# A change to a kernel

A Trainium2 kernel in raw Bass. Each change is traced through the code before it is run; then its result is given, and at the end why.

## The inputs

From the reference program:

~~~python
D_MODEL = 1024
BATCH = 1
SEQ = 512
DEPTH = 1
MIX_WIDTH = D_MODEL
MOBA_WIDTH = MIX_WIDTH // 2
MOBA_HEAD_DIM = 64
MOBA_HEADS = MOBA_WIDTH // MOBA_HEAD_DIM
MOBA_BLOCK = 256
MOBA_TOPK = 3
QUERY_CHUNK = 128
GDN_WIDTH = MIX_WIDTH - MOBA_WIDTH
GDN_HEAD_DIM = 128
GDN_HEADS = GDN_WIDTH // GDN_HEAD_DIM
GDN_CONV = 4
GDN_CHUNK = 64
IN_SPLITS = (MOBA_WIDTH,) * 4 + (GDN_WIDTH,) * 4 + (GDN_HEADS, GDN_HEADS)
IN_WIDTH = sum(IN_SPLITS)
RMS_EPS = 1e-6
NEG_INF = -1e30
CHUNK = 64
EPS = 1e-6
LRU_WIDTH = D_MODEL
LRU_HEADS = 8
LRU_HEAD_DIM = LRU_WIDTH // LRU_HEADS
LRU_CONV = 4
LRU_C = 8.0
CONV_WIDTH = D_MODEL
CONV_GROUPS = 8
CONV_K = 3
N_BRANCHES = 2
IN_COLS = 2 * LRU_WIDTH + 3 * CONV_WIDTH + N_BRANCHES * D_MODEL
PEER_HEADS = 8
PEER_NKEYS = 128
PEER_N = PEER_NKEYS * PEER_NKEYS
PEER_DKEY = 256
PEER_HALF = PEER_DKEY // 2
PEER_TOPK = 16
PEER_BLOCK = 128
_drawn_inputs = setup_inputs
def setup_inputs(seed=0):
    out = dict(first_inputs(seed))
    for name, value in second_inputs(seed + 1).items():
        if name != "x":
            out[name + "_2"] = value
    return out
def setup_inputs(seed=0):
    import zlib
    import numpy as np
    out = dict(_drawn_inputs(seed))
    spreads = {}
    factors = {'norm1_g_2': 2.831,
     'conv_a_b_2': 15.427,
     'b_a_2': 64.0,
     'b_x_2': 64.0,
     'norm2_g_2': 26.392,
     'final_g_2': 8.077}
    for name, (base, spread) in spreads.items():
        noise = np.random.default_rng([zlib.crc32(name.encode()), seed]).standard_normal(out[name].shape)
        drawn = base * np.exp(spread * noise) if base else spread * noise
        out[name] = __import__('jax').numpy.asarray(drawn.astype(out[name].dtype))
    for name, factor in factors.items():
        out[name] = (out[name] * factor).astype(out[name].dtype)
    return out
~~~

## The kernel

This version passes the check below. Parts that the changes do not touch are left out, as marked.

~~~python
from contextlib import ExitStack
from itertools import groupby
import concourse.bass as bass
from concourse import mybir
F32 = mybir.dt.float32
F32R = mybir.dt.float32r
BF16 = mybir.dt.bfloat16
U32 = mybir.dt.uint32
ALU = mybir.AluOpType
ACT = mybir.ActivationFunctionType
AX_X = mybir.AxisListType.X
P = 128
T = 512
TT = T // P
D = 1024
DC = D // P
# ... lines 17 to 22 left out
Z_FROM = 24
DP0 = 12
G_HEADS = 4
G_CONV = 4
BA = 2 * G_HEADS
LEVELS = 7
SEC = 256
L_HEADS = 8
PEER_HEADS, NKEYS, TOPK = 8, 128, 16
EXPERT_TILES = NKEYS
EARLY = 24
DENSE = T - P
LAST = TT - 1
SLOTS = 5
GROUPS = 2 * PEER_HEADS
COLS, _at = {}, 0
for _name, _n in (("norm_pre", 8), ("norm1", 8), ("norm2", 8), ("conv", 48), ("conv_a", 32),
                  ("conv_a_b", 8), ("b_a", 8), ("b_x", 8), ("conv_b", 24), ("lam", 8)):
    COLS[_name] = (_at, _n)
# ... lines 42 to 44 left out
class Chain:
    def __init__(self, eng, sem, i=None, per=0, done=0):
        self.eng, self.sem, self.i, self.per, self.n, self.done = eng, sem, i, per, 0, done
    def value(self):
        return self.done + self.n if self.i is None else self.i * self.per + (self.done + self.n)
    def add(self, ins):
        self.n += 1
        ins.then_inc(self.sem, 1)
    def wait(self):
        self.eng.wait_ge(self.sem, self.value())
    def __call__(self, ins):
        self.add(ins)
        self.wait()
    def end(self):
        assert self.i is None or self.n == self.per, (self.n, self.per)
def after(count):
    return count + 1
class Kit:
    def __init__(self, nc, ctx):
        self.nc, self.ctx, self.used, self.over = nc, ctx, [], []
    def sb(self, name, shape, dt=F32, ctx=None, side=None):
        return (ctx or self.ctx).enter_context(self.nc.sbuf_tensor(name, shape, dt, side=side))
    def sem(self, name):
        self.used.append(self.nc.alloc_semaphore(name=name))
        return self.used[-1]
    def credit(self):
        engines = (self.nc.sync, self.nc.scalar, self.nc.vector, self.nc.tensor)
        for n, sem in enumerate(self.used):
# ... lines 73 to 76 left out
        for _, group in groupby(enumerate(self.over), lambda at: at[1].num - at[0]):
            nums = [sem.num for _, sem in group]
            self.nc.gpsimd.sem_clear(range(nums[0], nums[-1] + 1))
        for sem in self.over:
# ... lines 81 to 83 left out
        self.over, self.used = self.over + self.used, []
    def sems(self, name, n):
        return [self.sem(f"{name}{i}") for i in range(n)]
def refined_rsqrt(chain, dve, out, root, square_sum, tmp, scale):
    chain(dve.tensor_scalar(square_sum, square_sum, scale, EPS, ALU.mult, ALU.add))
    chain(dve.reciprocal(out, root))
    chain(dve.tensor_tensor(tmp, out, out, ALU.mult))
    chain(dve.tensor_tensor(tmp, tmp, square_sum, ALU.mult))
# ... lines 92 to 99 stand in the diff
        k, stat = self.k, self.stat
        for t in range(TT):
            if x_in is not None:
                act.wait_ge(x_in[t], 16)
            act.activation(self.xs[t], k.xh[:, t, :], ACT.Square, accum_out=stat[:, t:t + 1]).then_inc(self.sq, 1)
        act.wait_ge(self.sq, TT)
        act.activation(stat[:, TT:2 * TT], stat[:, 0:TT], ACT.Sqrt, scale=1.0 / D, bias=k.eps[:, 0:1]).then_inc(self.root, 1)
# ... lines 107 to 119 stand in the diff
            dve.tensor_scalar(self.xs[t], k.xh[:, t, :], stat[:, 2 * TT + t:2 * TT + t + 1], None, ALU.mult
                              ).then_inc(self.scaled, 1)
    def lows(self, dve):
        k = self.k
        hi, lo = self.out
        for c in range(DC):
            dve.wait_ge(self.his, c + 1)
            dve.scalar_tensor_tensor(out=lo[:, c, :], in0=k.ps[c][:, :], scalar=k.cols[:, self.w0 + c:self.w0 + c + 1],
                                     in1=hi[:, c, :].bitcast(F32), op0=ALU.mult, op1=ALU.subtract).then_inc(self.los, 1)
    def tensor(self, pe):
        k = self.k
        for t in range(TT):
            pe.wait_ge(self.scaled, t + 1)
            for c in range(DC):
                mm = pe.transpose(k.ps[c][:, t * P:(t + 1) * P], self.xs[t][:, c * P:(c + 1) * P], k.ident[:, :])
                if t == TT - 1:
# ... lines 136 to 141 stand in the diff
    w_dram = io["w_in"][0].rearrange("(c p) n -> p c n", p=P)
    w0, n_ch = COLS["conv"][0], 3 * G_HEADS
    per, sections = SEC // P, 2
# ... lines 145 to 147 left out
    with ExitStack() as st:
        raw = [k.sb(f"p_raw{b}", [P, DC, SEC], ctx=st) for b in range(sections)]
        whi = [k.sb(f"p_whi{b}", [P, DC, SEC], F32R, ctx=st) for b in range(sections)]
        wlo = [k.sb(f"p_wlo{b}", [P, DC, SEC], F32R, ctx=st) for b in range(sections)]
# ... lines 152 to 154 left out
        bias = k.sb("p_bias", [P, 2, G_HEADS], ctx=st)
        z = k.sb("p_z", [P, 3, TT, G_HEADS], ctx=st)
        acc, sq, root = ([k.sb(f"p_{n}{b}", [P, T], ctx=st) for b in range(2)] for n in ("acc", "sq", "root"))
        raw_in, w_hi, w_lo = (k.sems(f"p_{n}", sections) for n in ("raw_in", "w_hi", "w_lo"))
        product, kept = k.sems("p_product", step), k.sems("p_kept", step)
        acc_done, silu_done, squared, summed, rooted, unit = (
            k.sems(f"p_{n}", 2) for n in ("acc_done", "silu_done", "squared", "summed", "rooted", "unit"))
        vec, w8_split, w8_product, ba_kept, bias_in, z_made, z_act, decay_rate, gates_done, masks = (
            k.sem(f"p_{n}") for n in ("vec", "w8_split", "w8_product", "ba_kept", "bias_in", "z_made", "z_act",
                                      "decay_rate", "gates_done", "masks"))
# ... lines 165 to 172 left out
        stat = k.sb("p_stat", [P, 4 * TT], ctx=st)
        rows = [k.sb(f"rows{n}", [P, P], ctx=st) for n in range(2)]
# ... lines 175 to 179 left out
        rows_in, other_rows_in, w8_in, ident_zero, ident_done, row_made, values_set, rows_turned, cols_done = (
            k.sem(n) for n in ("rows_in", "other_rows_in", "w8_in", "ident_zero", "ident_done", "row_made", "values_set", "rows_turned", "cols_done"))
# ... lines 182 to 192 left out
        norm = NormAndTurn(nc, k, "p_norm", src, "norm_pre", [late[:, t, :] for t in range(TT)], stat)
# ... lines 194 to 294 left out
                def high(i, b):
                    act.wait_ge(raw_in[b], after(i * 16 + 16))
                    act.activation(whi[b][:, :, :], raw[b][:, :, :], ACT.Copy).then_inc(w_hi[b], 1)
# ... lines 298 to 366 left out
                def low(i, b):
                    dve.wait_ge(w_hi[b], after(i + 1))
                    dve.tensor_tensor(wlo[b][:, :, :], raw[b][:, :, :], whi[b][:, :, :].bitcast(F32),
                                      ALU.subtract).then_inc(w_lo[b], 1)
# ... lines 371 to 437 left out
    hi, lo = xt
# ... lines 439 to 443 left out
        whi, wlo = ([k.sb(f"a_{n}{b}", [P, DC, P], F32R, ctx=st) for b in range(2)] for n in ("whi", "wlo"))
        raw_in, w_hi, w_lo = (k.sems(f"a_{n}", 2) for n in ("raw_in", "w_hi", "w_lo"))
# ... lines 446 to 454 left out
        stat = k.sb("a_stat", [P, 4, 4 * TT], ctx=st)
# ... lines 456 to 462 left out
        pair_ready, scored, logits_made, max_neg, exped, turned, kept_t, weighted, normed, vec = (
            k.sem(f"a_{n}") for n in ("pair_ready", "scored", "logits_made", "max_neg", "exped", "turned", "kept_t",
                                      "weighted", "normed", "vec"))
# ... lines 466 to 496 left out
                def turn(i, n):
                    p, b, qt = steps[n]
                    pe.wait_ge(exped, after(i * n_steps + n + 1))
                    pe.wait_ge(kept_t, before(i, n, 2))
                    for kt in range(qt + 1):
                        mm = pe.transpose(k.ps[2 + n % 2][:, kt * P:(kt + 1) * P], probs[:, n % 3, kt * P:(kt + 1) * P], k.ident[:, :])
                    mm.then_inc(turned, 1)
# ... lines 504 to 554 left out
                def low(j):
                    dve.wait_ge(w_hi[j % 2], after(j // 2 + 1))
                    dve.tensor_tensor(wlo[j % 2][:, :, :], raw[j % 2][:, :, :], whi[j % 2][:, :, :].bitcast(F32), ALU.subtract
                                      ).then_inc(w_lo[j % 2], 1)
# ... lines 559 to 590 left out
                def high(j):
                    if j >= 2:
                        act.wait_ge(raw_in[j % 2], after(j // 2 * 16))
                        act.wait_ge(z_product, after(j - 1))
                    act.activation(whi[j % 2][:, :, :], raw[j % 2][:, :, :], ACT.Copy).then_inc(w_hi[j % 2], 1)
# ... lines 596 to 615 left out
def delta_prepare(nc, k, qkv, gates, kept):
    beta, g = gates
    H = G_HEADS
    heads = lambda ap: ap.rearrange("p (h n) -> p h n", h=H)
    with ExitStack() as st:
        two = lambda name: [k.sb(f"d_{name}{a}", [P, H, P], ctx=st) for a in range(2)]
        qst, kst, vst, dec, at, m, mt, x, tmp = (two(n) for n in ("q", "k", "v", "dec", "at", "m", "mt", "x", "tmp"))
# ... lines 623 to 631 left out
        with nc.Block() as block:
# ... lines 633 to 730 left out
            def _(pe):
                with pe.Fori(0, TT // 2) as i:
# ... lines 733 to 769 left out
                    for lv in range(1, LEVELS):
# ... lines 771 to 777 left out
                        for a in range(2):
# ... lines 779 to 784 left out
                            for h in range(H):
                                if lv < last:
# ... lines 787 to 793 stand in the diff
    o = mixed[:, :, half:D]
    heads = lambda ap: ap.rearrange("p (h n) -> p h n", h=H)
    order = (4, 5, 0, 1, 2, 3)
    with ExitStack() as st:
        late_w = [[k.sb(f"o1_{n}{c}", [P, D], F32R, ctx=st) for n in ("whi", "wlo")] for c in range(2, DC)]
        S = k.sb("s_S", [P, H, P], ctx=st)
# ... lines 800 to 802 left out
        stat = k.sb("m_stat", [P, 4, TT * H], ctx=st)
        norm_w = k.sb("m_norm_w", [P, 1], ctx=st)
        m32 = k.sb("m_m32", [P, 4, T], ctx=st)
# ... lines 806 to 809 left out
        raw = [*(flat(x_raw[:, n, :, :]) for n in range(5)), last_raw[:, :], *(flat(x_raw[:, n, :, :]) for n in range(5, 7))]
        first_w = [[k.sb(f"o1_{n}{c}", [P, D], F32R, ctx=st) for n in ("whi", "wlo")] for c in range(2)]
# ... lines 812 to 828 stand in the diff
        k.begin()
        with nc.Block() as block:
            @block.sync
            def _(sp):
                for c in range(6):
                    sp.dma_start(raw[c], io["w_out"][0, c * P:(c + 1) * P, :]).then_inc(raw_in[c], 16)
# ... lines 835 to 846 left out
            def _(pe):
# ... lines 848 to 906 left out
                def part(c, n):
                    t, f = n // 2, slice(n % 2 * T, n % 2 * T + T)
                    for x, w in ((hi, whi), (hi, wlo), (lo, whi)):
                        mm = pe.matmul(k.ps[n][:, :], x[:, c, t * P:(t + 1) * P], w[c][:, f],
                                       start=(c == 0 and x is hi and w is whi), stop=(c == DC - 1 and x is lo))
                    if c == DC - 1:
                        mm.then_inc(closed, 1)
# ... lines 914 to 927 left out
                pe.wait_ge(s["w_lo"], DC)
                for n in range(2 * LAST):
                    for c in (6, 7):
                        part(c, n)
                pe.wait_ge(s["m32_d"], 4)
# ... lines 933 to 938 stand in the diff
                    dve.wait_ge(s["sq_done"], t + 1)
                    dve.tensor_reduce(stat[:, 0, t * H:(t + 1) * H], sq[:, t, :, :], AX_X, ALU.add).then_inc(s["summed"], 1)
                dve.memset(S[:, :, :], 0.0).then_inc(s_done, 1)
                dve.tensor_scalar(neg[:, :, :], kept["rates"][:, :, 0, :], -1.0, None, ALU.mult).then_inc(neg_done, 1)
# ... lines 943 to 979 left out
                        dve.tensor_scalar(v, v, stat[:, 2, t * H + h:t * H + h + 1], None, ALU.mult).then_inc(s["scaled"], 1)
                dve.wait_ge(s["w_in"], 16)
                dve.wait_ge(s["lo_done"], 4)
                def gate(c):
                    dve.wait_ge(s["turned_d"], c - 3)
                    dve.wait_ge(s["silu_d"], c - 3)
                    dve.scalar_tensor_tensor(out=m32[:, c % 4, :], in0=k.ps[6 + c % 2][:, :], scalar=norm_w[:, 0:1],
                                             in1=z_proj[:, c, :], op0=ALU.mult, op1=ALU.mult).then_inc(s["m32_d"], 1)
                def low(c):
                    dve.wait_ge(s["hi_d"], c - 3)
                    dve.tensor_tensor(lo[:, c, :], m32[:, c % 4, :], hi[:, c, :].bitcast(F32), ALU.subtract).then_inc(s["lo_d"], 1)
                for c in (4, 6):
                    gate(c)
                    gate(c + 1)
                    low(c)
# ... lines 995 to 1001 stand in the diff
                    dve.wait_ge(post_rooted, t + 1)
                    refined_rsqrt(chain, dve, inverse, root, square_sum, tmp, 1.0 / D)
                    for n in range(2 * t, 2 * t + 2):
                        f = slice(n % 2 * T, n % 2 * T + T)
                        if n >= 2:
                            dve.wait_ge(total, n - 1)
                        dve.scalar_tensor_tensor(out=normed[n % 2], in0=k.ps[n][:, :], scalar=inverse,
# ... lines 1009 to 1014 stand in the diff
                    pool.wait_ge(s["copied"], c + 1)
                    pool.wait_ge(s["silu_a"], c + 1)
                    pool.tensor_tensor(m32[:, c % 4, :], m32[:, c % 4, :], z_proj[:, c, :], ALU.mult).then_inc(s["m32_done"], 1)
                def low(c):
                    pool.wait_ge(s["hi_done"], c + 1)
                    pool.tensor_tensor(lo[:, c, :], m32[:, c % 4, :], hi[:, c, :].bitcast(F32), ALU.subtract).then_inc(s["lo_done"], 1)
# ... lines 1021 to 1024 left out
                    pool.tensor_tensor(wlo[c], raw[c], whi[c].bitcast(F32), ALU.subtract).then_inc(s["w_lo"], 1)
# ... lines 1026 to 1036 left out
            def _(act):
# ... lines 1038 to 1045 left out
                def high(c):
                    act.wait_ge(s["m32_done"], c + 1)
                    act.activation(hi[:, c, :], m32[:, c % 4, :], ACT.Copy).then_inc(s["hi_done"], 1)
# ... lines 1049 to 1089 left out
                act.wait_ge(s["summed"], TT)
                act.activation(stat[:, 1, :], stat[:, 0, :], ACT.Sqrt, scale=1.0 / P, bias=k.eps[:, 0:1]).then_inc(s["rooted"], 1)
                for c in range(4, DC):
# ... lines 1093 to 1103 stand in the diff
                        if n >= 2:
                            act.wait_ge(half_squared, n - 1)
                        act.activation(junk[n % 2], k.ps[n][:, :], ACT.Square,
                                       accum_out=halves[:, t, n % 2:n % 2 + 1]).then_inc(half_squared, 1)
                    act.wait_ge(sums_done, t + 1)
# ... lines 1109 to 1127 stand in the diff
            def _(sp):
                for c in range(2, DC):
# ... lines 1130 to 1176 stand in the diff
def mixers(nc, k, io, src, out, raw, split_to, out_raw):
    hi, lo = src
# ... lines 1179 to 1181 left out
    with ExitStack() as st:
        whi, wlo = split_to
        w_gate = k.sb("x_w_gate", [P, 2, P], ctx=st)
        work = k.sb("x_work", [P, 15, T], ctx=st)
        xc, r, ig, tau, den, e, a, mult, h, ge, vb, cv, yb, sa, sb_ = (work[:, n, :] for n in range(15))
        rate = k.sb("x_rate", [P, 4, L_HEADS], ctx=st)
        raw_in, w_hi, w_lo, product = (k.sems(f"x_{n}", 7) for n in ("raw_in", "w_hi", "w_lo", "product"))
        names = ("gate_in", "rate_act", "rate_done", "xc_done", "r_ready", "i_ready", "r_done", "i_done", "tau_done",
                 "sqrt_in", "mult_done", "vb_kept", "ge_done", "sa_done", "sb_done", "m_done", "hi_done", "lo_done", "vec", "cv_done", "bb_done", "out_hi")
        s = {n: k.sem(f"x_{n}") for n in names}
        lam0, nl = COLS["lam"]
        col = lambda name, i, j=0, per=L_HEADS: k.cols[:, bass.ds(i + (COLS[name][0] + j * per), 1)]
# ... lines 1194 to 1201 stand in the diff
                def load(i, first):
                    for n in range(7):
                        if not first:
                            sp.wait_ge(w_lo[n], after(i))
                            sp.dma_start(raw[n][:, :, :], w_dram[:, :, bass.ds(i * P + W_COLUMNS[n] * D, P)]).then_inc(raw_in[n], 16)
# ... lines 1207 to 1219 left out
            def _(dve):
                def split(i, n, first=False):
                    if not first:
                        dve.wait_ge(raw_in[n], after(i * 16))
                        dve.wait_ge(product[n], after(i))
# ... lines 1225 to 1231 stand in the diff
                    split(0, n, True)
                order = Chain(dve, s["rate_done"], done=1)
# ... lines 1234 to 1319 left out
            def _(pe):
# ... lines 1321 to 1329 left out
                def sections(i, first=False):
# ... lines 1331 to 1344 left out
                    section(i, GA)
                    pe.wait_ge(s["sa_done"], after(i))
# ... lines 1347 to 1353 stand in the diff
            @block.scalar
            def _(act):
                act.activation(rate[:, 3, :], k.cols[:, lam0:lam0 + nl], ACT.Abs).then_inc(s["rate_act"], 1)
                act.wait_ge(s["rate_act"], after(1))
                act.activation(rate[:, 0, :], rate[:, 3, :], ACT.Exp, scale=-1.0).then_inc(s["rate_act"], 1)
                norm.highs(act)
                act.wait_ge(s["rate_done"], after(4 + 1 + 2 * (ATANH_TERMS - 2) + 5))
                with act.Fori(0, L_HEADS) as i:
# ... lines 1362 to 1371 left out
                    act.activation(mult[:, :], den[:, :], ACT.Sqrt, scale=-1.0).then_inc(s["mult_done"], 1)
# ... lines 1373 to 1375 left out
                    act.activation(sa[:, :], k.ps[5][:, :], ACT.Sigmoid).then_inc(s["sa_done"], 1)
                    act.wait_ge(product[MB], after(i + 1))
# ... lines 1378 to 1384 stand in the diff
    w_dram = io["peer_wq_2"][0].rearrange("(c p) n -> p c n", p=P)
    steps = 4
    per = GROUPS // steps
    heads = H // steps
    sections = 2 * steps
# ... lines 1390 to 1397 stand in the diff
        rest = k.sb("k_rest", [P, TT * per, NKEYS], ctx=st)
        top = k.sb("k_top", [P, TT * per, K], ctx=st)
# ... lines 1400 to 1405 left out
        total = k.sb("k_total", [P, 2, steps, pairs], ctx=st)
        pos = k.sb("k_pos", [P, pairs, K], U32, ctx=st)
        part = k.sb("k_part", [P, 2, pairs, K], U32, ctx=st)
# ... lines 1409 to 1424 left out
        raw_in, w_hi, w_lo = k.sems("k_raw_in", 2), k.sems("k_w_hi", 4), k.sems("k_w_lo", 4)
# ... lines 1426 to 1431 left out
        def low(eng, sec):
            b = sec % 4
            eng.wait_ge(w_hi[b], after(sec // 4 + 1))
            eng.tensor_tensor(wlo[b][:, :, :], raw[sec % 2][:, :, :], whi[b][:, :, :].bitcast(F32), ALU.subtract
                              ).then_inc(w_lo[b], 1)
# ... lines 1437 to 1444 stand in the diff
                for sec in range(sections):
                    if sec >= 2:
                        sp.wait_ge(w_lo[(sec - 2) % 4], after((sec - 2) // 4 + 1))
                        sp.dma_start(raw[sec % 2][:, :, :], w_dram[:, :, sec * SEC:(sec + 1) * SEC]).then_inc(raw_in[sec % 2], 16)
                    if sec == 1:
                        sp.dma_start(sc[1][:, :, :], keys).then_inc(s["keys_in"], 16)
                        sp.dma_start(residual, k.xh[:, :, :]).then_inc(s["residual_out"], 16)
# ... lines 1452 to 1474 left out
            def _(pe):
# ... lines 1476 to 1486 left out
                def scores(i, n):
                    pe.wait_ge(q_kept[n], after(i + 1))
                    for t in range(TT):
# ... lines 1490 to 1496 stand in the diff
                for g in range(GROUPS):
                    mm = pe.transpose(k.ps[4 + g // 4][:, g % 4 * P:(g % 4 + 1) * P], sc[1][:, g, :], k.ident[:, :])
                    if g % 4 == 3:
                        mm.then_inc(s["keys_turned"], 1)
                def turn(e):
                    if e >= EARLY:
                        return
                    pe.wait_ge(u_in[e % 2], after(16 * (e // 2 + 1)))
                    if e:
                        pe.wait_ge(u_copied, after(4 * e))
                    for c in range(DC):
                        mm = pe.transpose(k.ps[c // 4][:, c % 4 * P:(c % 4 + 1) * P], u_raw[e % 2][:, c * P:(c + 1) * P],
                                          k.ident[:, :])
                    mm.then_inc(u_turned, 1)
# ... lines 1511 to 1544 left out
            def _(act):
                def high(sec):
                    b = sec % 4
                    if sec >= 2:
                        act.wait_ge(raw_in[sec % 2], after(16 * (sec // 2)))
                    if sec >= 4:
                        act.wait_ge(product[2 * (sec % 2) + 1], after(sec // 2 - 1))
                    act.activation(whi[b][:, :, :], raw[sec % 2][:, :, :], ACT.Copy).then_inc(w_hi[b], 1)
                def copy(e):
# ... lines 1554 to 1558 left out
                    else:
                        act.wait_ge(w_lo[3], after(2))
                    if e >= 4:
                        act.wait_ge(u_product, after(e - 3))
                    for f in range(2):
# ... lines 1564 to 1570 stand in the diff
                    act.wait_ge(s["keys_turned"], after(n + 1))
                    act.activation(kt[:, 4 * n:4 * n + 4, :].rearrange("p g n -> p (g n)"), k.ps[4 + n][:, :], ACT.Copy
# ... lines 1573 to 1608 left out
            def _(pool):
                for sec in range(4, sections):
                    low(pool, sec)
                for e in range(EARLY):
                    pool.wait_ge(u_copied, after(4 * (e + 1)))
                    pool.tensor_tensor(u_lo[e % 4], u_turn[e % 2], u_hi[e % 4].bitcast(F32), ALU.subtract).then_inc(u_low, 1)
# ... lines 1615 to 1627 stand in the diff
                for i in range(steps):
# ... lines 1629 to 1704 left out
                dve.tensor_copy(by_step(rows["weight"][:, :]), of_last(2)).then_inc(rows_done, 1)
# ... lines 1706 to 1714 left out
PER = 4
TOK_TILE = 4
# ... lines 1717 to 1725 left out
    hi, lo = src
# ... lines 1727 to 1736 left out
        raw = [k.xh[:, 2 + b, :] for b in range(2)]
# ... lines 1738 to 1762 left out
        def ahead(n, u, by=1):
# ... lines 1764 to 1778 left out
        rest, gain = k.sb("v_residual", [P, TT, D], ctx=st), rows["slots"][PER]
# ... lines 1780 to 1783 left out
        acted, weighed, summed = (k.sem(f"v_{n}") for n in ("acted", "weighed", "summed"))
        v_rounds = EXPERT_TILES // PER
        tiles_at = lambda at, n: spread[:, at:at + DC * n, :].rearrange("p (t a) n -> p t (a n)", t=n)
        y, junk = tiles_at(0, TT), tiles_at(DC * TT, 2)
        stat = k.sb("v_stat", [P, 4, TT], ctx=st)
# ... lines 1789 to 1791 left out
        gain_in, res_in, closed, added, squared, rooted, vec, done, stored = (
            k.sem(f"v_{n}") for n in ("gain_in", "res_in", "closed", "added", "squared", "rooted", "vec", "done", "stored"))
# ... lines 1794 to 1911 left out
                def turn(n, u):
                    b, before = place(n, u)
                    pe.wait_ge(s["raw_in"][b], after(before * 16))
                    pe.wait_ge(s["lo_done"][b], after(before * 2))
                    for f in range(2):
                        for c in range(4 * f, 4 * f + 4):
                            mm = pe.transpose(k.ps[2 * b + f][:, c % 4 * P:(c % 4 + 1) * P], raw[b][:, c * P:(c + 1) * P], k.ident[:, :])
                        mm.then_inc(s["turned"][b], 1)
# ... lines 1920 to 1978 left out
                def low(n, u):
                    b, before = place(n, u)
                    for f in range(2):
                        dve.wait_ge(s["hi_done"][b], after(before * 2 + (f + 1)))
                        dve.tensor_tensor(ulo[b][:, 4 * f:4 * f + 4, :], k.ps[2 * b + f][:, :].rearrange("p (c n) -> p c n", c=4),
                                          uhi[b][:, 4 * f:4 * f + 4, :].bitcast(F32), ALU.subtract).then_inc(s["lo_done"][b], 1)
# ... lines 1985 to 2097 left out
                def high(n, u):
                    b, before = place(n, u)
                    act.wait_ge(s["product"][b], after(before))
                    for f in range(2):
                        act.wait_ge(s["turned"][b], after(before * 2 + (f + 1)))
                        act.activation(uhi[b][:, 4 * f:4 * f + 4, :], k.ps[2 * b + f][:, :].rearrange("p (c n) -> p c n", c=4),
                                       ACT.Copy).then_inc(s["hi_done"][b], 1)
# ... lines 2105 to 2170 left out
def build(nc, io, out):
    with ExitStack() as ctx:
        k = Kit(nc, ctx)
        k.ps = [ctx.enter_context(nc.psum_tensor(f"bank{b}", [P, T], F32)) for b in range(8)]
        k.ident = k.sb("ident", [P, P])
        k.cols = k.sb("cols", [P, NCOLS])
        k.eps = k.sb("eps", [P, 1])
        k.row = k.sb("row", [P, NKEYS])
        k.xh = k.sb("xh", [P, TT, D])
        k.norm_stat = k.sb("norm_stat", [P, 4 * TT])
        w_in_2 = io["w_in_2"][0].rearrange("(c p) n -> p c n", p=P)
        x_right, o_right = ctx.enter_context(ExitStack()), ctx.enter_context(ExitStack())
        with ExitStack() as st:
# ... lines 2184 to 2188 left out
            mixed = k.sb("mixed", [P, TT, D], ctx=st)
            z_proj = k.sb("z_proj", [P, DC, T], ctx=st)
            gates = (k.sb("beta", [P, TT, G_HEADS], ctx=st), k.sb("g", [P, TT, G_HEADS], ctx=st))
            rates = k.sb("kept_rates", [P, TT, 2, G_HEADS], ctx=st)
            with ExitStack() as st2:
                proj = k.sb("proj", [P, Z_FROM, T], ctx=st2)
                with ExitStack() as st3:
                    xt = (k.sb("xt_hi", [P, DC, T], F32R, ctx=st3), k.sb("xt_lo", [P, DC, T], F32R, ctx=st3))
# ... lines 2197 to 2201 left out
                x_raw = k.sb("x_raw", [P, 7, DC, P], ctx=x_right, side="right")
                qkv = proj[:, DP0:Z_FROM, :]
                kept = {n: proj[:, at:at + TT, :].rearrange("p c (h n) -> p c h n", h=G_HEADS)
                        for n, at in (("intra", Q0), ("inv", K0), ("kdec", V0))}
                kept["v"] = x_raw[:, 5:7, :, :].rearrange("p a (t h) n -> p (a t) h n", h=G_HEADS)
                kept["rates"] = rates
                delta_prepare(nc, k, qkv, gates, kept)
# ... lines 2209 to 2215 stand in the diff
        w_query = io["peer_wq_2"][0].rearrange("(c p) n -> p c n", p=P)
        q_right = ctx.enter_context(ExitStack())
        with ExitStack() as st:
            mt = (k.sb("g_hi", [P, DC, T], F32R, ctx=st), k.sb("g_lo", [P, DC, T], F32R, ctx=st))
            o_raw = [k.sb(f"o2_raw{b}", [P, D], ctx=st) for b in range(2)]
            split_to = tuple([k.sb(f"x_{n}{s}", [P, DC, P], F32R, ctx=st) for s in range(7)] for n in ("whi", "wlo"))
            with ExitStack() as st2:
                xt = (k.sb("xt2_hi", [P, DC, T], F32R, ctx=st2), k.sb("xt2_lo", [P, DC, T], F32R, ctx=st2))
                mixers(nc, k, io, xt, mt, [x_raw[:, n, :, :] for n in range(7)], split_to, o_raw)
# ... lines 2225 to 2233 stand in the diff
        weights = nc.dram_tensor("weights", (EXPERT_TILES, P, DENSE - P), F32, kind="Internal").ap()
        with ExitStack() as st:
            chosen = k.sb("chosen", [P, 3, DENSE + TOK_TILE], ctx=st)
            rows = {"x": k.sb("row_x", [P, D], ctx=st), "index": k.sb("row_index", [P, P], U32, ctx=st),
# ... lines 2238 to 2244 stand in the diff
            rows["dot"] = k.sb("row_dot", [P, P], ctx=st)
            rows["slots"] = [k.sb(f"row_slot{n}", [P, D], ctx=st) for n in range(SLOTS)]
            expert_products(nc, k, io, xt, chosen, rows, acts, early_out, weights, spread, residual, out)
# ... lines 2248 to 2252 left out
def kernel(**inputs):
# ... lines 2254 to 2257 left out
    arrays, io = {}, {}
    for name in _INS:
        a = _np.ascontiguousarray(inputs[name])
        arrays[f"in_{name}_dram"] = a
        io[name] = nc.dram_tensor(f"in_{name}_dram", a.shape, mybir.dt.from_np(a.dtype), kind="ExternalInput").ap()
# ... lines 2263 to 2266 left out
~~~

## The check

Each version is built for the chip and then run in the instruction-level simulator with its race detector on. The run must end, and the outputs must be finite and agree with the reference within bounds. A version can fail by a data race, a semaphore race, a deadlock, NaN or inf, wrong values, a read of memory that it has not written, or a refusal by the build. The simulator fills memory that was never written with NaN and refuses most reads of bytes that still belong to an earlier tile.

## Change 1, to the kernel above

~~~diff
--- before.py
+++ after.py
@@ -92,8 +92,8 @@
     chain(dve.tensor_scalar(tmp, tmp, -0.5, 1.5, ALU.mult, ALU.add))
     chain(dve.tensor_tensor(out, out, tmp, ALU.mult))
 class NormAndTurn:
-    def __init__(self, nc, k, tag, out, weight, xs, stat, rooted=False):
-        self.k, self.out, self.w0, self.xs, self.stat, self.rooted = k, out, COLS[weight][0], xs, stat, rooted
+    def __init__(self, nc, k, tag, out, weight, xs, stat, in_banks=False):
+        self.k, self.out, self.w0, self.xs, self.stat, self.in_banks = k, out, COLS[weight][0], xs, stat, in_banks
         self.vec, self.sq, self.root, self.scaled, self.turned, self.his, self.los = (
             k.sem(f"{tag}_{n}") for n in ("vec", "sq", "root", "scaled", "turned", "hi", "lo"))
     def squares(self, act, x_in=None):
@@ -107,13 +107,13 @@
     def highs(self, act):
         k = self.k
         for c in range(DC):
-            act.wait_ge(self.turned, c + 1)
+            if not self.in_banks:
+                act.wait_ge(self.turned, c + 1)
             act.activation(self.out[0][:, c, :], k.ps[c][:, :], ACT.Copy, scale=k.cols[:, self.w0 + c:self.w0 + c + 1]
                            ).then_inc(self.his, 1)
     def scale(self, dve):
         k, stat = self.k, self.stat
-        if not self.rooted:
-            dve.wait_ge(self.root, 1)
+        dve.wait_ge(self.root, 1)
         refined_rsqrt(Chain(dve, self.vec), dve, stat[:, 2 * TT:3 * TT], stat[:, TT:2 * TT], stat[:, 0:TT],
                       stat[:, 3 * TT:4 * TT], 1.0 / D)
         for t in range(TT):
@@ -136,6 +136,33 @@
                     mm.then_inc(self.turned, 1)
     def low_ready(self, pe, c):
         pe.wait_ge(self.los, c + 1)
+class NextNorm:
+    def __init__(self, k, tag, xs, total):
+        self.k, self.xs, self.total, self.stat = k, xs, total, k.norm_stat
+        self.squared, self.rooted, self.vec, self.scaled = (k.sem(f"{tag}_next_{n}") for n in ("squared", "rooted", "vec", "scaled"))
+    def square(self, act, t):
+        k, stat = self.k, self.stat
+        act.wait_ge(self.total, 2 * t + 2)
+        act.activation(self.xs[t], k.xh[:, t, :], ACT.Square, accum_out=stat[:, t:t + 1]).then_inc(self.squared, 1)
+        act.wait_ge(self.squared, t + 1)
+        act.activation(stat[:, TT + t:TT + t + 1], stat[:, t:t + 1], ACT.Sqrt, scale=1.0 / D, bias=k.eps[:, 0:1]).then_inc(self.rooted, 1)
+    def scale(self, dve, chain, t):
+        k, stat = self.k, self.stat
+        square_sum, root, inverse, tmp = (stat[:, n * TT + t:n * TT + t + 1] for n in range(4))
+        dve.wait_ge(self.rooted, t + 1)
+        refined_rsqrt(chain, dve, inverse, root, square_sum, tmp, 1.0 / D)
+        dve.tensor_scalar(self.xs[t], k.xh[:, t, :], inverse, None, ALU.mult).then_inc(self.scaled, 1)
+    def turn(self, pe):
+        k = self.k
+        pe.wait_ge(self.scaled, LAST)
+        for c in range(DC):
+            if c == 2 * LAST:
+                pe.wait_ge(self.total, 2 * TT)
+            for t in range(LAST):
+                pe.transpose(k.ps[c][:, t * P:(t + 1) * P], self.xs[t][:, c * P:(c + 1) * P], k.ident[:, :])
+        pe.wait_ge(self.scaled, TT)
+        for c in range(DC):
+            pe.transpose(k.ps[c][:, LAST * P:T], self.xs[LAST][:, c * P:(c + 1) * P], k.ident[:, :])
 def project_first(nc, k, io, src, w8, proj, gates, z_raw):
     hi, lo = src
     beta, g = gates
@@ -787,7 +814,7 @@
                                     pe.matmul(b1[:, h, :], mt[a][:, h, :], x[a][:, h, :], start=True, stop=True)
                                 mm = pe.matmul(b2[:, h, :], x[a][:, h, :], mt[a][:, h, :], start=True, stop=True)
                             mm.then_inc(s["dm_ready"][a], 1)
-def scan_gate_project(nc, k, io, gates, kept, qkv, mixed, z_proj, xt, x_raw, last_raw, stat_next, next_loads):
+def scan_gate_project(nc, k, io, gates, kept, qkv, mixed, z_proj, xt, x_raw, last_raw, next_loads):
     hi, lo = xt
     beta, _ = gates
     H, half = G_HEADS, A_HEADS * A_DH
@@ -812,17 +839,17 @@
         whi, wlo = ([pair[n][:, :] for pair in first_w + late_w] for n in range(2))
         sq = kept["v"]
         post_w = zv[:, :, :, :].rearrange("p a h n -> p (a h n)")
-        squares = [mixed[:, n, :] for n in range(2)]
-        junk, normed = ([mixed[:, n, f * T:(f + 1) * T] for f in range(2)] for n in (2, 3))
+        junk, normed = ([m32[:, n + f, :] for f in range(2)] for n in (0, 2))
         ks, qs, tz, intra, upd, z_done, vn_done, o_kept, o_done, s_done, neg_done = (
             k.sem(f"s_{n}") for n in ("ks", "qs", "tz", "intra", "upd", "z_done", "vn_done", "o_kept", "o_done", "s_done", "neg_done"))
         names = ("w_in", "sq_done", "summed", "rooted", "vec", "scaled", "silu_a", "silu_d", "turned", "turned_d", "copied", "m32_done", "hi_done",
                  "lo_done", "m32_d", "hi_d", "lo_d", "w_hi", "w_lo")
         s = {n: k.sem(f"m_{n}") for n in names}
         raw_in = k.sems("o1_raw_in", DC)
-        closed, next_in, total_squared, total, post_in, half_squared, sums_done, post_rooted, post_vec, normed_done = (
-            k.sem(f"o1_{n}") for n in ("closed", "next_in", "total_squared", "total", "post_in", "half_squared", "sums_done", "rooted",
+        closed, next_in, total, post_in, half_squared, sums_done, post_rooted, post_vec, normed_done = (
+            k.sem(f"o1_{n}") for n in ("closed", "next_in", "total", "post_in", "half_squared", "sums_done", "rooted",
                                        "vec", "normed_done"))
+        following = NextNorm(k, "o1", [mixed[:, t, :] for t in range(TT)], total)
         KS, TZ, UPD, QS, INTRA = 0, 2, 4, 6, 7
         pairs = [(h, h // 2, slice(h % 2 * P, (h % 2 + 1) * P)) for h in range(H)]
         a_bank = (KS, KS + 1, QS, KS)
@@ -933,6 +960,7 @@
                 for n in range(2 * LAST, 2 * TT):
                     for c in range(DC):
                         part(c, n)
+                following.turn(pe)
             @block.vector
             def _(dve):
                 def sum_squares(t):
@@ -995,7 +1023,7 @@
                     low(c + 1)
                 chain = Chain(dve, post_vec)
                 dve.wait_ge(post_in, 16)
-                for t in range(TT):
+                def post(t):
                     square_sum, root, inverse, tmp = (post_stat[:, n, t:t + 1] for n in range(4))
                     dve.wait_ge(half_squared, 2 * t + 2)
                     dve.tensor_tensor(square_sum, halves[:, t, 0:1], halves[:, t, 1:2], ALU.add).then_inc(sums_done, 1)
@@ -1009,6 +1037,14 @@
                                                  in1=post_w[:, f], op0=ALU.mult, op1=ALU.mult).then_inc(normed_done, 1)
                         dve.wait_ge(normed_done, n + 1)
                         dve.tensor_tensor(k.xh[:, t, f], k.xh[:, t, f], normed[n % 2], ALU.add).then_inc(total, 1)
+                post(0)
+                post(1)
+                following.scale(dve, chain, 0)
+                post(2)
+                following.scale(dve, chain, 1)
+                following.scale(dve, chain, 2)
+                post(3)
+                following.scale(dve, chain, 3)
             @block.gpsimd
             def _(pool):
                 def gate(c):
@@ -1093,11 +1129,6 @@
                     weight_high(c)
                 for c in range(4, DC):
                     high_delta(c)
-                def square(t):
-                    act.wait_ge(total, 2 * t + 2)
-                    if t >= 2:
-                        act.wait_ge(total_squared, t - 1)
-                    act.activation(squares[t % 2], k.xh[:, t, :], ACT.Square, accum_out=stat_next[:, t:t + 1]).then_inc(total_squared, 1)
                 for t in range(TT):
                     for n in range(2 * t, 2 * t + 2):
                         act.wait_ge(closed, n + 1)
@@ -1109,19 +1140,19 @@
                     act.activation(post_stat[:, 1, t:t + 1], post_stat[:, 0, t:t + 1], ACT.Sqrt, scale=1.0 / D, bias=k.eps[:, 0:1]
                                    ).then_inc(post_rooted, 1)
                     if t:
-                        square(t - 1)
-                square(TT - 1)
-                act.wait_ge(total_squared, TT)
-                act.activation(stat_next[:, TT:2 * TT], stat_next[:, 0:TT], ACT.Sqrt, scale=1.0 / D, bias=k.eps[:, 0:1])
-def project_out(nc, k, tag, weight, src, raw, stat_next, next_loads, ahead):
+                        following.square(act, t - 1)
+                    if t == 2:
+                        following.square(act, t)
+                following.square(act, LAST)
+def project_out(nc, k, tag, weight, src, raw, ahead, query_raw, query, query_hi, query_lo):
     hi, lo = src
     with ExitStack() as st:
-        whi, wlo = ahead
+        whi, wlo = ([*part, *part, *(k.sb(f"{tag}_{n}{c}", [P, D], F32R, ctx=st) for c in range(4, DC))] for part, n in zip(ahead, ("whi", "wlo")))
         warm = k.sb(f"{tag}_warm", [P, 1], ctx=st)
-        raw_in, w_hi, w_lo = k.sems(f"{tag}_raw_in", 2), k.sems(f"{tag}_w_hi", 2), k.sems(f"{tag}_w_lo", 2)
-        used, summed, next_in, total_squared, total = (
-            k.sem(f"{tag}_{n}") for n in ("used", "summed", "next_in", "total_squared", "total"))
-        squares = k.sb(f"{tag}_squares", [P, 2, D], ctx=st)
+        xs = k.sb(f"{tag}_xs", [P, TT, D], ctx=st)
+        raw_in, w_hi, w_lo, query_in = (k.sems(f"{tag}_{n}", 2) for n in ("raw_in", "w_hi", "w_lo", "query_in"))
+        used, summed, total, query_split, vec = (k.sem(f"{tag}_{n}") for n in ("used", "summed", "total", "query_split", "vec"))
+        following = NextNorm(k, tag, [xs[:, t, :] for t in range(TT)], total)
         k.begin()
         with nc.Block() as block:
             @block.sync
@@ -1130,47 +1161,58 @@
                     if c >= 4:
                         sp.wait_ge(w_lo[c % 2], c // 2 - 1)
                     sp.dma_start(raw[c % 2][:, :], weight[c * P:(c + 1) * P, :]).then_inc(raw_in[c % 2], 16)
-                for to, part in next_loads:
-                    sp.dma_start(to, part).then_inc(next_in, 16)
-                sp.wait_ge(next_in, 16 * len(next_loads))
+                    if c == 4:
+                        for n in range(2):
+                            sp.dma_start(query_raw[n][:, :, :], query[n]).then_inc(query_in[n], 16)
+                for n in range(2):
+                    sp.wait_ge(query_in[n], 16)
             @block.vector
             def _(dve):
                 for c in range(2, DC):
                     b = c % 2
                     dve.wait_ge(raw_in[b], 16 * (c // 2))
-                    dve.wait_ge(used, c - 1)
-                    dve.tensor_copy(whi[b][:, :], raw[b][:, :]).then_inc(w_hi[b], 1)
+                    if c < 4:
+                        dve.wait_ge(used, c - 1)
+                    dve.tensor_copy(whi[c][:, :], raw[b][:, :]).then_inc(w_hi[b], 1)
                     dve.wait_ge(w_hi[b], c // 2)
-                    dve.tensor_tensor(wlo[b][:, :], raw[b][:, :], whi[b][:, :].bitcast(F32), ALU.subtract).then_inc(w_lo[b], 1)
-                for n in range(2 * TT):
-                    t, f = n // 2, slice(n % 2 * T, n % 2 * T + T)
-                    dve.wait_ge(summed, n + 1)
-                    dve.tensor_tensor(k.xh[:, t, f], k.xh[:, t, f], k.ps[n][:, :], ALU.add).then_inc(total, 1)
+                    dve.tensor_tensor(wlo[c][:, :], raw[b][:, :], whi[c][:, :].bitcast(F32), ALU.subtract).then_inc(w_lo[b], 1)
+                dve.wait_ge(query_split, 1)
+                dve.tensor_tensor(query_lo[:, :, :], query_raw[0][:, :, :], query_hi[:, :, :].bitcast(F32), ALU.subtract)
+                chain = Chain(dve, vec)
+                for t in range(TT):
+                    for n in range(2 * t, 2 * t + 2):
+                        f = slice(n % 2 * T, n % 2 * T + T)
+                        dve.wait_ge(summed, n + 1)
+                        dve.tensor_tensor(k.xh[:, t, f], k.xh[:, t, f], k.ps[n][:, :], ALU.add).then_inc(total, 1)
+                    following.scale(dve, chain, t)
             @block.tensor
             def _(pe):
-                for c in range(DC):
+                def part(c, n):
+                    t, f = n // 2, slice(n % 2 * T, n % 2 * T + T)
+                    for x, w in ((hi, whi), (hi, wlo), (lo, whi)):
+                        mm = pe.matmul(k.ps[n][:, :], x[:, c, t * P:(t + 1) * P], w[c][:, f],
+                                       start=(c == 0 and x is hi and w is whi), stop=(c == DC - 1 and x is lo))
+                    return mm
+                for c in range(4):
                     if c >= 2:
-                        pe.wait_ge(w_lo[c % 2], c // 2)
+                        pe.wait_ge(w_lo[c % 2], 1)
                     for n in range(2 * TT):
-                        t, f = n // 2, slice(n % 2 * T, n % 2 * T + T)
-                        for x, w in ((hi, whi), (hi, wlo), (lo, whi)):
-                            mm = pe.matmul(k.ps[n][:, :], x[:, c, t * P:(t + 1) * P], w[c % 2][:, f],
-                                           start=(c == 0 and x is hi and w is whi), stop=(c == DC - 1 and x is lo))
-                        if c == DC - 1:
-                            mm.then_inc(summed, 1)
-                    if c < DC - 1:
-                        mm.then_inc(used, 1)
+                        mm = part(c, n)
+                    mm.then_inc(used, 1)
+                for n in range(2 * TT):
+                    for c in range(4, DC):
+                        if n == 0:
+                            pe.wait_ge(w_lo[c % 2], c // 2)
+                        mm = part(c, n)
+                    mm.then_inc(summed, 1)
+                following.turn(pe)
             @block.scalar
             def _(act):
                 act.activation(warm[:, :], k.eps[:, :], ACT.Sqrt)
+                act.wait_ge(query_in[0], 16)
+                act.activation(query_hi[:, :, :], query_raw[0][:, :, :], ACT.Copy).then_inc(query_split, 1)
                 for t in range(TT):
-                    act.wait_ge(total, 2 * t + 2)
-                    if t >= 2:
-                        act.wait_ge(total_squared, t - 1)
-                    act.activation(squares[:, t % 2, :], k.xh[:, t, :], ACT.Square, accum_out=stat_next[:, t:t + 1]
-                                   ).then_inc(total_squared, 1)
-                act.wait_ge(total_squared, TT)
-                act.activation(stat_next[:, TT:2 * TT], stat_next[:, 0:TT], ACT.Sqrt, scale=1.0 / D, bias=k.eps[:, 0:1])
+                    following.square(act, t)
 XA, VB, CB, BB, GA, MA, MB = range(7)
 W_COLUMNS = {XA: 0, GA: 1, VB: 2, BB: 3, CB: 4, MA: 5, MB: 6}
 ATANH_TERMS = 9
@@ -1194,8 +1236,7 @@
         VEC = 17
         w_out_in = k.sem("x_w_out_in")
         k.credit()
-        norm = NormAndTurn(nc, k, "x_norm", src, "norm1",
-                           [work[:, 2 * t:2 * t + 2, :].rearrange("p a n -> p (a n)") for t in range(TT)], k.norm_stat, rooted=True)
+        norm = NormAndTurn(nc, k, "x_norm", src, "norm1", None, k.norm_stat, in_banks=True)
         with nc.Block() as block:
             @block.sync
             def _(sp):
@@ -1225,7 +1266,6 @@
                     dve.tensor_copy(whi[n][:, :, :], raw[n][:, :, :]).then_inc(w_hi[n], 1)
                     dve.wait_ge(w_hi[n], after(i + 1))
                     dve.tensor_tensor(wlo[n][:, :, :], raw[n][:, :, :], whi[n][:, :, :].bitcast(F32), ALU.subtract).then_inc(w_lo[n], 1)
-                norm.scale(dve)
                 split(0, XA, True)
                 norm.lows(dve)
                 for n in range(1, 7):
@@ -1347,7 +1387,6 @@
                     section(i, MA)
                     pe.wait_ge(s["sb_done"], after(i))
                     section(i, MB)
-                norm.tensor(pe)
                 sections(0, True)
                 with pe.Fori(1, L_HEADS) as i:
                     sections(i)
@@ -1378,7 +1417,7 @@
                     act.activation(sb_[:, :], k.ps[6][:, :], ACT.Sigmoid).then_inc(s["sb_done"], 1)
                     act.wait_ge(s["m_done"], after(i + 1))
                     act.activation(mhi[:, i, :], h[:, :], ACT.Copy).then_inc(s["hi_done"], 1)
-def choose_experts(nc, k, io, src, raw, chosen, rows, residual, acts, early_out):
+def choose_experts(nc, k, io, src, raw, query_hi, query_lo, chosen, rows, residual, acts, early_out):
     H, K, LOW = PEER_HEADS, TOPK, -3.0e38
     hi, lo = src
     keys = io["peer_subkeys_2"][0].rearrange("h s n c -> n (h s) c")
@@ -1390,8 +1429,8 @@
     pairs = TT * heads
     ROW0, MID, CAND = K, K + 7 * 8, K + 7 * 8 + 8
     with ExitStack() as st:
-        whi = [k.sb(f"k_whi{b}", [P, DC, SEC], F32R, ctx=st) for b in range(4)]
-        wlo = [k.sb(f"k_wlo{b}", [P, DC, SEC], F32R, ctx=st) for b in range(4)]
+        whi = [query_hi, *(k.sb(f"k_whi{b}", [P, DC, SEC], F32R, ctx=st) for b in range(1, 4))]
+        wlo = [query_lo, *(k.sb(f"k_wlo{b}", [P, DC, SEC], F32R, ctx=st) for b in range(1, 4))]
         qt = k.sb("k_qt", [P, per, T], ctx=st)
         sc = [k.sb(f"k_sc{b}", [P, TT * per, NKEYS], ctx=st) for b in range(2)]
         kt = k.sb("k_t", [P, GROUPS, P], ctx=st)
@@ -1437,8 +1476,7 @@
         gain = k.sb("k_gain", [P, D], ctx=st)
         gain_in, row_made, rows_done = k.sem("k_gain_in"), k.sem("k_row_made"), k.sem("k_rows_done")
         k.credit()
-        xs = [a[:, 8 * n:8 * n + 8, :].rearrange("p g n -> p (g n)") for a in (sc[0], rest) for n in range(2)]
-        norm = NormAndTurn(nc, k, "k_norm", src, "norm2", xs, k.norm_stat, rooted=True)
+        norm = NormAndTurn(nc, k, "k_norm", src, "norm2", None, k.norm_stat, in_banks=True)
         with nc.Block() as block:
             @block.sync
             def _(sp):
@@ -1490,7 +1528,6 @@
                         mm = pe.matmul(k.ps[4 + t][:, n * P:(n + 1) * P], qt[:, n, t * P:(t + 1) * P],
                                        kt[:, i * per + n, :], start=True, stop=True)
                     mm.then_inc(scored[n], 1)
-                norm.tensor(pe)
                 pe.wait_ge(q_kept[0], after(0))
                 queries(0, 0, 0, True).then_inc(product[0], 1)
                 pe.wait_ge(s["keys_in"], after(16))
@@ -1564,7 +1601,6 @@
                         half = slice(f * T, (f + 1) * T)
                         act.activation(u_turn[e % 2][:, half], k.ps[f][:, :], ACT.Copy).then_inc(u_copied, 1)
                         act.activation(u_hi[e % 4][:, half], k.ps[f][:, :], ACT.Copy).then_inc(u_copied, 1)
-                high(0)
                 norm.highs(act)
                 high(1)
                 for n in range(4):
@@ -1615,13 +1651,14 @@
             @block.vector
             def _(dve):
                 order = Chain(dve, s["vec"], done=1)
-                norm.scale(dve)
-                low(dve, 0)
+                dve.sem_inc(w_hi[0], 1)
+                dve.sem_inc(w_lo[0], 1)
                 norm.lows(dve)
                 low(dve, 1)
                 dve.wait_ge(gain_in, after(16))
-                dve.wait_ge(norm.scaled, TT)
-                dve.tensor_tensor(rows["x"][:, :], xs[LAST], gain[:, :], ALU.mult).then_inc(row_made, 1)
+                inverse_of_last = k.norm_stat[:, 2 * TT + LAST:2 * TT + TT]
+                dve.scalar_tensor_tensor(out=rows["x"][:, :], in0=k.xh[:, LAST, :], scalar=inverse_of_last, in1=gain[:, :],
+                                         op0=ALU.mult, op1=ALU.mult).then_inc(row_made, 1)
                 dve.wait_ge(row_made, after(1))
                 for sec in range(2, 4):
                     low(dve, sec)
@@ -2209,7 +2246,7 @@
                 k.end_stage()
             last_raw = k.sb("o1_raw", [P, D], ctx=o_right, side="right")
             xt = tuple(k.sb(f"mt_{n}", [P, DC, T], F32R, ctx=o_right, side="right") for n in ("hi", "lo"))
-            scan_gate_project(nc, k, io, gates, kept, qkv, mixed, z_proj, xt, x_raw, last_raw, k.norm_stat,
+            scan_gate_project(nc, k, io, gates, kept, qkv, mixed, z_proj, xt, x_raw, last_raw,
                               [(x_raw[:, n, :, :], w_in_2[:, :, W_COLUMNS[n] * D:W_COLUMNS[n] * D + P]) for n in range(7)])
             k.end_stage()
         o_right.close()
@@ -2225,9 +2262,10 @@
                 k.end_stage()
             x_right.close()
             q_raw = [k.sb(f"q_raw{b}", [P, DC, SEC], ctx=q_right, side="right") for b in range(2)]
-            project_out(nc, k, "o2", io["w_out_2"][0], mt, o_raw, k.norm_stat,
-                        next_loads=[(q_raw[n][:, :, :], w_query[:, :, n * SEC:(n + 1) * SEC]) for n in range(2)],
-                        ahead=tuple([part[n][:, :, :].rearrange("p c n -> p (c n)") for n in (XA, VB)] for part in split_to))
+            query_hi, query_lo = (k.sb(f"q_{n}", [P, DC, SEC], F32R, ctx=q_right, side="right") for n in ("hi", "lo"))
+            project_out(nc, k, "o2", io["w_out_2"][0], mt, o_raw,
+                        tuple([part[n][:, :, :].rearrange("p c n -> p (c n)") for n in (XA, VB)] for part in split_to),
+                        q_raw, [w_query[:, :, n * SEC:(n + 1) * SEC] for n in range(2)], query_hi, query_lo)
             k.end_stage()
         residual = nc.dram_tensor("residual", (P, TT, D), F32, kind="Internal").ap()
         acts = nc.dram_tensor("acts", (EXPERT_TILES, P, DENSE), F32, kind="Internal").ap()
@@ -2238,7 +2276,7 @@
                     "weight": k.sb("row_weight", [P, P], ctx=st)}
             xt = (k.sb("xt3_hi", [P, DC, T], F32R, ctx=st), k.sb("xt3_lo", [P, DC, T], F32R, ctx=st))
             early_out = [nc.alloc_semaphore(name=f"early_out{n}") for n in range(4)]
-            choose_experts(nc, k, io, xt, q_raw, chosen, rows, residual, acts, early_out)
+            choose_experts(nc, k, io, xt, q_raw, query_hi, query_lo, chosen, rows, residual, acts, early_out)
             k.end_stage()
             q_right.close()
             spread = k.sb("u_spread", [P, NKEYS, P], ctx=st)
~~~

### Trace

1. The diff in order.
- `NormAndTurn`: `rooted` becomes `in_banks`; `highs` skips `turned` when it is set, and `scale` always waits on `root`.
- `NextNorm` is new: `squared`, `rooted`, `vec`, `scaled`, `k.norm_stat` (16 columns), `xs[t]`, banks 0 to 7.
- `scan_gate_project`: `junk` becomes m32 slots 0 and 1, `normed` slots 2 and 3; `xs[t] = mixed[:, t, :]`; tensor ends with `following.turn(pe)`; vector gets `post(t)` interleaved with `following.scale`; scalar gets `following.square`.
- `project_out`: eight weight pairs with four new tiles each of `whi` and `wlo`, `xs`, the query loads and the split of section 0, `part(c, n)`, and `following`.
- `mixers`: `norm.scale` and `norm.tensor` go.
- `choose_experts`: the same, plus `query_hi` and `query_lo` as slot 0, two `sem_inc`, and `rows["x"]` from `k.xh`.
- `build`: two right-side tiles of 8 KiB and new arguments.

2. Does `junk` in m32 overwrite something live? Act writes `junk[0]` only after `closed >= 1`. That increment comes from `part(7, 0)`, whose matmuls use `lo[:, 7, :]`. The last delta low is `low(7)`, after `low(4..6)`. The lines that make PE wait on `lo_d` are among those left out, but the reads of `lo[:, 7, :]` are not new. Reuse is guarded by `act.wait_ge(half_squared, n - 1)` for `junk` and `dve.wait_ge(total, n - 1)` for `normed`. No new fault is shown here.

3. Order of the vector stream in the scan stage: `post(0)`, `post(1)`, `scale(0)`, `post(2)`, `scale(1)`, `scale(2)`, `post(3)`, `scale(3)`. `scale(t)` waits `rooted >= t + 1`.

4. The scalar stream, run by hand with TT = 4 and LAST = 3.
- t=0: halves 0 and 1, wait `sums_done >= 1`, root; no square.
- t=1: halves 2 and 3, root, `square(0)`: `squared` 1, `rooted` 1.
- t=2: halves 4 and 5, root, `square(1)` through `if t:`, then `square(2)` through `if t == 2:`: `squared` 3, `rooted` 3.
- t=3: halves 6 and 7, wait `sums_done >= 4`, root, then `if t:` gives `square(2)` a second time: `squared` 4, `rooted` 4.
- After the loop `square(3)`: `squared` 5, `rooted` 5.

Is the early `square(2)` needed? Yes: vector runs `scale(2)` before `post(3)`, and act at t=3 waits on `sums_done` from `post(3)`. The early call avoids a deadlock, but nothing removes the call at t=3. `square(2)` is issued twice.

5. What does the second `square(2)` touch? It writes `xs[2] = mixed[:, 2, :]` and `stat[:, 2]`, then `stat[:, 6]`. Its wait is `total >= 6`, long satisfied. Before it act has passed `sums_done >= 4`, which vector issues after the `scale(2)` instructions.
- PE runs `pe.wait_ge(self.scaled, LAST)`, which needs 3: the scaled copies of t=0, 1 and 2. All three come from vector before `post(3)`.
- PE then issues `pe.transpose(k.ps[c][:, t * P:...], self.xs[t]...)` for t=0..2, so it reads `xs[2]` for c=0..7.
- Nothing in `turn` waits on `squared` or `rooted`, and the second square has no wait on PE transposes. `total >= 8` before c=6 comes from vector and says nothing of act's second square.

The PE reads of `mixed[:, 2, :]` and act's second write of it are therefore unordered. The write over the vector engine's scaled copy is ordered by a later vector instruction's `sums_done`, not by `scaled`.

6. Does the `rooted` count also slip? `scale(3)` waits `rooted >= 4`, meant for `square(3)`. The duplicate makes it 4. Vector can then read `stat[:, 7]` before act's Sqrt for t=3 writes it, and can rewrite `stat[:, 3]` while act accumulates into it. Likewise `squared` is already 4 after the duplicate, so `act.wait_ge(self.squared, 4)` in `square(3)` does not await that call's own accumulator. The Trainium skill's VectorE page says a ScalarE accumulator output used as the next op's `scale` operand is read stale without a semaphore, so issue order does not close this. These are more unordered accesses.

7. Banks in `turn`: banks 0 to 5 are free once `scaled >= 3`, since `scale(2)` follows `post(2)` with `total >= 6`. Banks 6 and 7 wait `total >= 8`. Act's reads of them end at `half_squared` 8, which `post(3)` waits for. That closes.

8. `project_out`: `whi[2]` and `whi[3]` alias slots 0 and 1, guarded by `used >= 1` and `used >= 2`; `whi[4..7]` are fresh. PE waits `w_lo[c % 2]` 1 for c=2,3, and 2, 2, 3, 3 for c=4..7, matching `c // 2`. Raw reload c=4 waits `w_lo[0] >= 1`. The query loads follow c=4 on sync, so `query_split` is reached and there is no cycle. Here `following.square(act, t)` runs once per t, and scale follows the adds of t. Clean.

9. `choose_experts`: `w_lo[0] >= after(1) = 2` is met by the credit plus the vector `sem_inc`. `low(4)` waits `w_hi[0] >= 3`: credit, `sem_inc`, `high(4)`. Sync must pass the first wait before section 4 can arrive, so pool's increment cannot stand in. `query_lo` is finished in the preceding block. `rows["x"]` reads `k.xh[:, 3, :]` and norm_stat column 11, both made earlier; vector waits `row_made` before `low(3)`, and sync's section 5 load waits on that low. Whether `u_raw` shares `k.xh` is left out.

10. Space in `project_out`, roughly: 18 KiB base, 32 `mt`, 8 `o_raw`, 56 split, 32 new weights, 16 `xs`, 32 on the right: about 194 of 208 KiB. It fits. In `choose_experts` 16 KiB only moves from left to right.

11. Ranking: the duplicated `square(2)` at t=3 is certain in the instruction stream. It puts an act write on `mixed[:, 2, :]` beside PE transposes of the same bytes with no wait between them, and it lets `scale(3)` through a count early. Wrong values would follow too, but the race detector should meet the unordered access first, in the scan stage. A data race is forecast.

Verdict before the run: it fails with a data race (chance of passing: 4 in 100).

### Result

The version failed with a data race.

~~~text
RaceCondition: Single-core race (core 0)
WRITE(mixed) without proper synchronization with prior op READ(mixed) which is PE instruction #1713, but this WRITE is only synchronized with PE instructions through #1710.
Prior Instruction I-3878 :  PE Matmult out=[dt.float32@bank0_set+256:[[512, 128], [1, 128]]] in=[dt.float32@ident_set:[[128, 128], [1, 128]], dt.float32@mixed_set+2048:[[4096, 128], [1, 128]]] start_tensor_calc=True stop_tensor_calc=True is_transpose=True tile_size=(128, 128) tile_position=(0, 0) 
Current Instruction I-4368 : ACT Activation wait:S[o1_total]>=6 out=[dt.float32@mixed_set+2048:[[4096, 128], [1, 1024]], dt.float32@norm_stat_set+2:[[16, 128], [1, 1]]] in=[dt.float32@xh_set+2048:[[4096, 128], [1, 1024]], 0, 1, 0] func=ActivationFunctionType.Square  update:S[o1_next_squared]++1
~~~

## Why change 1 failed

Another version passed the same check. Against the failing version:

~~~diff
--- before.py
+++ after.py
@@ -1139,7 +1139,10 @@
                     act.wait_ge(sums_done, t + 1)
                     act.activation(post_stat[:, 1, t:t + 1], post_stat[:, 0, t:t + 1], ACT.Sqrt, scale=1.0 / D, bias=k.eps[:, 0:1]
                                    ).then_inc(post_rooted, 1)
-                    if t:
+                    if t == 1:
+                        act.wait_ge(s["turned"], 4)
+                        act.wait_ge(s["turned_d"], 4)
+                    if t in (1, 2):
                         following.square(act, t - 1)
                     if t == 2:
                         following.square(act, t)
~~~

In the scalar stream of `scan_gate_project`, `if t:` calls `following.square(act, t - 1)` and `if t == 2:` calls it for `t`. At t=2 this issues squares 1 and 2; at t=3 it issues square 2 again.

The first square 2 is ordered: it feeds `rooted`, then `scale(2)`, then `scaled` 3, on which `turn` waits. The repeat waits only on `total >= 6`, already met, and on the PE work behind `sums_done` 4. It then writes `mixed[:, 2, :]`, the message's `mixed_set+2048`, with `norm_stat_set+2`. PE #1713, whose output is at `bank0_set+256`, is the c=0, t=2 transpose of those bytes. The write is synchronized only through #1710. The deciding rule comes from the message: a write needs synchronization with the earlier read.

`if t in (1, 2):` drops the call at t=3 and cures the race. The `turned` and `turned_d` waits before square 0 concern earlier work and do not remove this pair; their need was not run alone.

A chip would be harmed too. The skill's overview calls unsynchronized access to the same memory a real hazard. The c=6 and c=7 transposes wait for `total` 8, which vector reaches only after act's last `post_rooted`. Act goes straight from that increment to the repeated square, so PE can read squares in place of scaled rows.

The trace in hindsight. Step 4 decided it by running the four trips and finding `squared` 4 before `square(3)`; step 5 named the same PE read and ACT write as the message. The result settles the PE pair. Step 5's further point, the overwrite of vector's scaled copy, is not named by the message. Step 6's early `rooted` 4 was a real second fault of the duplicate; the passing version lacks it, since `rooted` is 3 until `square(3)`. Step 2 rested on left-out `lo_d` waits, and no step tested the earlier `turned` reads of `mixed` against square 0.

To carry over. When a call is moved earlier for one loop index to suit another engine's order, list every trip's calls and check that each index is issued once. A duplicate can rewrite a buffer whose readers were released by the first call and push a counting semaphore one ahead.
